# A change to a kernel

A Trainium2 kernel in raw Bass. Each change is traced through the code before it is run; then its result is given, and at the end why.

## The inputs

From the reference program:

~~~python
D_MODEL = 2048
BATCH = 1
SEQ = 256
DEPTH = 2
N_MIXERS = 2
N_S5 = (DEPTH + 1) // 2
N_DSA = DEPTH // 2
S5_GROUP = 16
S5_GROUPS = D_MODEL // S5_GROUP
S5_STATE = 64
DT_MIN = 0.001
DT_MAX = 0.1
N_HEADS = 16
HEAD_DIM = D_MODEL // N_HEADS
IDX_HEADS = 16
IDX_DIM = 64
TOPK_MAX = 256
Q_BLOCK = 128
ROPE_THETA = 10000.0
DSA_IN = 3 * D_MODEL + IDX_HEADS * IDX_DIM + IDX_HEADS + IDX_DIM
D_FF = ((8 * D_MODEL // 3 + 255) // 256) * 256
ALPHA = (2.0 * DEPTH) ** 0.25
BETA = (8.0 * DEPTH) ** -0.25
LN_EPS = 1e-5
kernel_name = "hybrid_s5_dsa_deepnorm_adaln"
_drawn_inputs = setup_inputs
def setup_inputs(seed: int = 0) -> dict:
    key = jax.random.key(seed)
    ks = jax.random.split(key, 24)
    f32 = jnp.float32
    D = D_MODEL
    def nrm(k, shape, scale):
        return jax.random.normal(k, shape, f32) * scale
    x = nrm(ks[0], (BATCH, SEQ, D), 1.0)
    c = nrm(ks[1], (BATCH, D), 1.0)
    positions = (jax.random.randint(ks[2], (BATCH, 1), 0, 4096) + jnp.arange(SEQ)[None, :]).astype(jnp.int32)
    ada_w = nrm(ks[3], (DEPTH, D, 6 * D), 0.1 * D ** -0.5)
    ada_b = nrm(ks[4], (DEPTH, 6 * D), 0.01)
    ln_g = 1.0 + nrm(ks[5], (DEPTH, 2, D), 0.02)
    ln_b = nrm(ks[6], (DEPTH, 2, D), 0.02)
    s5_in_w = nrm(ks[7], (N_S5, D, D), D ** -0.5)
    n_idx = jnp.arange(S5_STATE, dtype=f32)
    s5_a_re = -0.5 * jnp.exp(nrm(ks[8], (N_S5, S5_GROUPS, S5_STATE), 0.05))
    s5_a_im = math.pi * n_idx + nrm(ks[9], (N_S5, S5_GROUPS, S5_STATE), 0.05)
    s5_log_dt = jax.random.uniform(ks[10], (N_S5, S5_GROUPS), f32, math.log(DT_MIN), math.log(DT_MAX))
    s5_b_re = nrm(ks[11], (N_S5, S5_GROUPS, S5_STATE, S5_GROUP), (2 * S5_GROUP) ** -0.5)
    s5_b_im = nrm(ks[12], (N_S5, S5_GROUPS, S5_STATE, S5_GROUP), (2 * S5_GROUP) ** -0.5)
    s5_c_re = nrm(ks[13], (N_S5, S5_GROUPS, S5_GROUP, S5_STATE), S5_STATE ** -0.5)
    s5_c_im = nrm(ks[14], (N_S5, S5_GROUPS, S5_GROUP, S5_STATE), S5_STATE ** -0.5)
    s5_d = nrm(ks[15], (N_S5, D), 1.0)
    s5_glu_w = nrm(ks[16], (N_S5, D, 2 * D), D ** -0.5)
    s5_glu_w = s5_glu_w.at[:, :, :D].multiply(BETA)
    s5_glu_b = nrm(ks[17], (N_S5, 2 * D), 0.01)
    dsa_in_w = nrm(ks[18], (N_DSA, D, DSA_IN), D ** -0.5)
    dsa_out_w = nrm(ks[19], (N_DSA, D, D), BETA * D ** -0.5)
    ffn_w_in = nrm(ks[20], (DEPTH, D, 2 * D_FF), D ** -0.5)
    ffn_w_out = nrm(ks[21], (DEPTH, D_FF, D), BETA * D_FF ** -0.5)
    return {"x": x, "c": c, "positions": positions, "ada_w": ada_w, "ada_b": ada_b,
            "ln_g": ln_g, "ln_b": ln_b, "s5_in_w": s5_in_w, "s5_a_re": s5_a_re, "s5_a_im": s5_a_im,
            "s5_log_dt": s5_log_dt, "s5_b_re": s5_b_re, "s5_b_im": s5_b_im, "s5_c_re": s5_c_re,
            "s5_c_im": s5_c_im, "s5_d": s5_d, "s5_glu_w": s5_glu_w, "s5_glu_b": s5_glu_b,
            "dsa_in_w": dsa_in_w, "dsa_out_w": dsa_out_w, "ffn_w_in": ffn_w_in, "ffn_w_out": ffn_w_out}
def setup_inputs(seed=0):
    import zlib
    import numpy as np
    out = dict(_drawn_inputs(seed))
    spreads = {}
    factors = {'ada_b': 4.95,
     's5_a_re': 64.0,
     's5_a_im': 36.584,
     's5_log_dt': 37.856,
     's5_b_re': 48.496,
     's5_b_im': 51.208,
     's5_c_re': 49.584,
     's5_c_im': 49.576,
     's5_glu_b': 8.0}
    for name, (base, spread) in spreads.items():
        noise = np.random.default_rng([zlib.crc32(name.encode()), seed]).standard_normal(out[name].shape)
        drawn = base * np.exp(spread * noise) if base else spread * noise
        out[name] = __import__('jax').numpy.asarray(drawn.astype(out[name].dtype))
    for name, factor in factors.items():
        out[name] = (out[name] * factor).astype(out[name].dtype)
    return out
~~~

## The kernel

This version passes the check below. Parts that the changes do not touch are left out, as marked.

~~~python
from contextlib import ExitStack
import numpy as np
import concourse.bass as bass
from concourse import mybir
F32 = mybir.dt.float32
F32R = mybir.dt.float32r
I32 = mybir.dt.int32
ALU = mybir.AluOpType
ACT = mybir.ActivationFunctionType
AXX = mybir.AxisListType.X
ds = bass.ds
P = 128
SEQ = 256
TOK = SEQ // P
D = 2048
KT = D // P
# ... lines 17 to 29 left out
NB = 512
UK = 2
KEY_K = 8
KEY_W = IDX_HEADS + IDX_DIM
RING = 4
CW = 1024
HALVES = D // CW
AW = 512
AU = D // P
VUNITS = HALVES * AU
FRONT = 2 * VUNITS
# ... lines 41 to 47 stand in the diff
G = D // AW
STREAM = [(0, 0, 3 * D, None, 2 * KT), (G, 0, 5 * D, 1, None), (2 * G, 1, 2 * D, 0, None), (3 * G, 1, 0, None, 4 * KT),
          (5 * G, 1, 3 * D, None, 6 * KT), (7 * G, 1, 5 * D, 1, None)]
# ... lines 51 to 53 left out
PIECES = ((0, 0), (1, 0), (0, HALF), (1, HALF))
# ... lines 55 to 65 left out
    for at, dim in ((0, HD), (HD // 2, IDX_DIM)):
# ... lines 67 to 75 left out
def build(nc, x, c, positions, ada_w, ada_b, ln_g, ln_b, s5_in_w, s5_a_re, s5_a_im, s5_log_dt, s5_b_re, s5_b_im,
          s5_c_re, s5_c_im, s5_d, s5_glu_w, s5_glu_b, dsa_in_w, dsa_out_w, ffn_w_in, ffn_w_out, consts, out):
    ctx = ExitStack()
    with ctx:
# ... lines 80 to 93 left out
        ctx.enter_context(nc.sbuf_tensor("slab", [P, top[0] // 4], F32))
        def at(name, where, shape, dtype=F32, plus=0):
            return nc.alloc_sbuf_tensor_at(name, shape, dtype, offset=base + MAP[where] + plus)
# ... lines 97 to 107 left out
        grow = at("grow", "growA", [P, 2 * D])
        ada_raw = at("ada_raw", "ada_raw", [P, ARING, AW])
        ada_acc = at("ada_acc", "ada_acc", [P, 2, AW])
        brow = at("brow", "brow", [P, AW])
        acc_hi = at("acc_hi", "brow", [P, AW], F32R, plus=2 * K)
        diagonal = at("diagonal", "brow", [P, AW // P, P], plus=2 * K)
# ... lines 114 to 120 stand in the diff
        gate_bias = at("gate_bias", "stgB", [P, NB], plus=2 * K)
        lnrow = at("lnrow", "lnrow", [P, 2, 2, NB])
        glub = at("glub", "lnrow", [P, 2, NB])
        stg = [at("stgA", "stgA", [P, TOK, NB]), at("stgB", "stgB", [P, TOK, NB])]
# ... lines 125 to 210 left out
        PS = [ctx.enter_context(nc.psum_tensor("psA", [P, TOK, NB], F32)),
              ctx.enter_context(nc.psum_tensor("psB", [P, TOK, NB], F32))]
        T = ctx.enter_context(nc.psum_tensor("psT", [P, 2, NB], F32))
        M = ctx.enter_context(nc.psum_tensor("psM", [P, 2, NB], F32))
        keys = M[:, 0, SEQ:2 * SEQ].rearrange("p (t c) -> p t c", t=TOK)
        def sem(name):
            return ctx.enter_context(nc.semaphore(name))
        w_landed = [sem(f"w_landed{n}") for n in range(RING)]
        w_hi_ready, w_lo_ready, w_used = sem("w_hi_ready"), sem("w_lo_ready"), sem("w_used")
# ... lines 220 to 222 left out
        ada_used, brow_landed, chunk_summed, chunk_stored = (sem("ada_used"), sem("brow_landed"), sem("chunk_summed"),
                                                          sem("chunk_stored"))
        col_landed = [sem(f"col_landed{n}") for n in range(CRING)]
        rows_read, rows_turned, cols_added = sem("rows_read"), sem("rows_turned"), sem("cols_added")
        col_used, bias_landed, bias_ready = sem("col_used"), sem("bias_landed"), sem("bias_ready")
        ps_free = [sem("psA_free"), sem("psB_free")]
        T_full, T_hi, T_free = sem("T_full"), sem("T_hi"), sem("T_free")
        rope_ready, rows_landed, row_used = sem("rope_ready"), [sem("rows_landed0"), sem("rows_landed1")], sem("row_used")
        glub_landed, sigmoid_done = sem("glub_landed"), sem("sigmoid_done")
        xn_ready, scale_ready, h_hi, h_ready = sem("xn_ready"), sem("scale_ready"), sem("h_hi"), sem("h_ready")
        var_ready, std_ready = sem("var_ready"), sem("std_ready")
        gained, half_full, last_landed = sem("gained"), sem("half_full"), sem("last_landed")
        dve = sem("dve")
        const_ready, constants = sem("const_ready"), sem("constants")
        x_landed, in_landed, b_landed, cm_landed = sem("x_landed"), sem("in_landed"), sem("b_landed"), sem("cm_landed")
        pe_prep, act_prep, dve_prep = sem("pe_prep"), sem("act_prep"), sem("dve_prep")
        lam_ready, lam_turned, lam_spread, cmask_ready = sem("lam_ready"), sem("lam_turned"), sem("lam_spread"), sem("cmask_ready")
        c_turned, c_stored, bbar_ready, bbar_turned = sem("c_turned"), sem("c_stored"), sem("bbar_ready"), sem("bbar_turned")
# ... lines 241 to 246 stand in the diff
        diag_ready, x_scaled = sem("diag_ready"), sem("x_scaled")
        gbias_landed, gate_ready, gate_full, gate_done = sem("gbias_landed"), sem("gate_ready"), sem("gate_full"), sem("gate_done")
        idx_full, idx_relu, idx_read = sem("idx_full"), sem("idx_relu"), sem("idx_read")
        key_raw, key_turned = sem("key_raw"), sem("key_turned")
        lg_read = sem("lg_read")
        lg_full, lg_ready, exp_done, p_ready, pT_full, pT_ready, o_full, o_hi, o_ready = (
            sem("lg_full"), sem("lg_ready"), sem("exp_done"), sem("p_ready"), sem("pT_full"), sem("pT_ready"),
            sem("o_full"), sem("o_hi"), sem("o_ready"))
        out_ready, out_landed = sem("out_ready"), sem("out_landed")
        class Run:
            def __init__(self, kind, n, w, col, row=0, units=KT // UK, layer=0, part=0, ada=(), dense=None, before=None):
                self.kind, self.n, self.w, self.row, self.units = kind, n, w, row, units
                self.col = col
                self.step = 2 * NB if col[1] - col[0] == NB else NB
                self.layer, self.part, self.before = layer, part, before
                self.ada, self.dense = list(ada), dense
# ... lines 263 to 269 stand in the diff
        for layer in range(DEPTH):
            if layer == 1:
                runs += [Run("rope", 4, dsa_in_w[0], (0, NB), layer=1, dense=(22, 3, 4, 19), before="ln"),
                         Run("idx", 1, dsa_in_w[0], (3 * D, 3 * D + NB), layer=1, ada=[(0, 1, 25)]),
                         Run("ki", 1, dsa_in_w[0], (3 * D + IDX_HEADS * IDX_DIM, 0), units=KT // KEY_K, layer=1),
                         Run("v", 2, dsa_in_w[0], (2 * D, 2 * D + NB), layer=1, dense=(26, 1, 6, 0)),
                         Run("z", 2, dsa_out_w[0], (0, NB), layer=1, part=2, ada=[(0, 1, 27)], before="attention")]
            done = 0
            for part, n in enumerate(parts):
                ada = [[[(1, 4, 5)], [], []], [[(1, 4, 28)], [], []]][layer][part]
                dense = [[None, (10, 5, 5, 0), (17, 4, 5, 0)], [None, None, None]][layer][part]
                z_ada = [[[(0, 2, 8)], [(0, 2, 15)], []], [[(0, 1, 31)], [], []]][layer][part]
                runs += [Run("ff", n, ffn_w_in[layer], (done * NB, D_FF + done * NB), layer=layer, part=part, ada=ada,
                             dense=dense, before="ln" if part == 0 else None),
# ... lines 284 to 291 left out
        unit = turn = hs = aT_parts = norms = 0
# ... lines 293 to 311 left out
        UNITS, TURNS, NORMS = unit, turn, norms
        AHEAD = RING - 1
        def splits_last(r):
            return r is runs[-1] or runs[runs.index(r) + 1].before == "ln"
        def whole(r, i, s):
            return r is glu and i + s == 0
# ... lines 318 to 324 left out
        for r in runs:
            for i in range(r.n):
                for n in range(r.per):
# ... lines 328 to 331 left out
                    slot = min(range(2 * RING if split(r, i, n // r.units) else RING), key=lambda k: (held[k], -k))
# ... lines 333 to 348 left out
        def filled_to(r):
            return r.unit + r.n * r.per if r is s5_in or splits_last(r) else UNITS
# ... lines 351 to 362 left out
        def ada_units(r, i, n):
            if r.dense:
                return [(r.dense[0] + c, k) for c, k in ada_spread(r, i, n)]
            q = chunk_of(r, i)
            return [(q, k) for k in ada_at(n, r.per)] if q is not None else []
        def ada_ended(r, i, n, later):
            if r.dense:
                at_ = i * r.per + n - later
                return [r.dense[0] + c for c, k in ada_spread(r, 0, at_) if k == AU - 1] if at_ >= 0 else []
            q = chunk_of(r, i)
            return [q] if q is not None and n == r.per - 5 + later else []
        def col_place(a):
            if a < FRONT:
                half, n = divmod(a, VUNITS)
                return n % 2, n // 2, half
            v, n = divmod(a, VUNITS)
# ... lines 379 to 386 stand in the diff
        def col_tile(a):
            n = col_slot(a)[0]
            return col_raw[0][:, n] if n < RING else col_raw[n // 2 - 1][:, n % 2]
        def col_tenant(a):
            return max((b for b in range(a) if col_slots[b] == col_slots[a]), default=-1)
        def glu_after(n):
# ... lines 393 to 399 stand in the diff
        def heads_by(step):
            first = min(max(3 * (step - WEIGH_AT), 0), IDX_HEADS)
# ... lines 402 to 419 left out
        def closing(r, i):
            if i:
                return r, i - 1
            before = runs.index(r) - 1
# ... lines 424 to 427 left out
            last = closing(r, i)
            return last if last and n == (READ_AT if last[0] is key_run else 3) else None
# ... lines 430 to 437 stand in the diff
        block = ctx.enter_context(nc.Block())
        @block.sync
        def _(sp):
            sp.dma_start(cst[:], consts).then_inc(in_landed, 16)
            sp.dma_start(cdn[0:KT], c.rearrange("b (t p) -> (b t) p", p=P)).then_inc(in_landed, 16)
            sp.dma_start(cdn[KT:2 * KT], s5_d.rearrange("b (t p) -> (b t) p", p=P)).then_inc(in_landed, 16)
            sp.dma_start(parn[0:64], ln_g.rearrange("i j (t p) -> (i j t) p", p=P)).then_inc(in_landed, 16)
            sp.dma_start(parn[64:128], ln_b.rearrange("i j (t p) -> (i j t) p", p=P)).then_inc(in_landed, 16)
            sp.dma_start(a_re[:], s5_a_re[0]).then_inc(in_landed, 16)
            sp.dma_start(a_im[:], s5_a_im[0]).then_inc(in_landed, 16)
            sp.dma_start(ldt[:], s5_log_dt[0].rearrange("(g o) -> g o", o=1)).then_inc(in_landed, 16)
            for row, c0 in ((0, 0), (32, 3 * D)):
                for layer in range(DEPTH):
                    sp.dma_start(biasn[64 * layer + row:64 * layer + row + 32],
                                 ada_b[layer, c0:c0 + 2 * D].rearrange("(a p) -> a p", p=P)).then_inc(bias_landed, 16)
            sp.dma_start(pos_i[:], positions.rearrange("b (a p) -> p (b a)", p=P), allow_slow_non_contiguous=True).then_inc(in_landed, 16)
# ... lines 454 to 461 stand in the diff
            def col_unit(a):
                v, k, half = col_place(a)
                c0 = (D, 0, 2 * D, 4 * D, 3 * D)[v] + half * CW
                if col_tenant(a) >= 0:
# ... lines 466 to 476 stand in the diff
                                 r.w[row:row + KEY_K * P, col:col + KEY_W].rearrange("(k p) n -> p k n", p=P)
                                 ).then_inc(w_landed[slot], 16)
                    return
                row = r.row + k * UK * P
                sp.dma_start(w_raw[:, slot], r.w[row:row + UK * P, col:col + NB].rearrange("(k p) n -> p k n", p=P)
                             ).then_inc(w_landed[slot], 16)
# ... lines 483 to 486 left out
            sp.dma_start(Bnat[0][:], s5_b_re[0]).then_inc(b_landed, 16)
            sp.dma_start(Bnat[1][:], s5_b_im[0]).then_inc(b_landed, 16)
            for a in range(MIXED):
                col_unit(a)
                if a == 3:
                    for ri, src in ((0, s5_c_re), (1, s5_c_im)):
# ... lines 493 to 499 stand in the diff
                    sp.wait_ge(w_lo_ready, n - RING + 1)
# ... lines 501 to 506 stand in the diff
                        m = a - FRONT
# ... lines 508 to 517 stand in the diff
                        if whole(r, i, n // r.units):
# ... lines 519 to 532 stand in the diff
                                    sp.wait_ge(w_used, product(r, 0, 0))
                                ada_unit(q_, k)
                        if q is not None:
                            if i == 1 and n == 0 and r.before == "ln":
                                sp.wait_ge(w_used, product(r, 0, 0))
# ... lines 538 to 540 left out
            for n in range(4 * TOK):
                t, chunk = divmod(n, 4)
                sp.wait_ge(out_ready, n + 1)
                sp.dma_start(out.rearrange("b (a p) d -> p (b a) d", p=P)[:, t, chunk * NB:(chunk + 1) * NB],
                             xz[:, t, chunk * NB:(chunk + 1) * NB]).then_inc(out_landed, 16)
            sp.wait_ge(out_landed, 16 * 4 * TOK)
# ... lines 547 to 614 left out
        def _(act):
            sent = [0]
            def hi_unit(u):
                act.wait_ge(w_landed[u % RING], ((rounded(u) - 1) // RING + 1) * 16)
                if tenants[u] >= 0:
                    act.wait_ge(w_used, tenants[u] + 1)
                elif slots[u] >= RING:
                    act.wait_ge(s5_done, 8)
                if key_run.unit <= u < key_run.unit + key_run.per:
                    nc.scalar.activation(key_flat(high(u)), key_flat(w_raw[:, u % RING]), ACT.Copy).then_inc(w_hi_ready, 1)
                else:
                    nc.scalar.activation(high(u), w_raw[:, u % RING], ACT.Copy).then_inc(w_hi_ready, 1)
                sent[0] = u + 1
            def hi_to(place, most, end):
                for u in ready_at(sent[0], place, most, end):
                    hi_unit(u)
# ... lines 631 to 664 left out
            def make_h(g):
                act.wait_ge(scale_ready, g // 2 + 1)
                act.wait_ge(T_full, s5_in.hturn + g + 1)
                if g >= 2:
                    act.wait_ge(h_ready, s5_in.h0 + g - 1)
                for j in range(4):
                    k = 4 * g + j
                    ins = nc.scalar.activation(staged[g % 2][:, j], T[:].rearrange("p a (b t) -> p (a b) t", t=SEQ)[:, j],
                                               ACT.Identity, scale=scol[:, k:k + 1], bias=bcol[:, k:k + 1])
                ins.then_inc(T_free, 1)
            def h_high(g):
                act.wait_ge(T_free, s5_in.hturn + g + 1)
                nc.scalar.activation(hT_hi[:, 4 * g:4 * g + 4], staged[g % 2][:], ACT.Copy).then_inc(h_hi, 1)
# ... lines 678 to 683 left out
                stored(Btab[0], n, b_turned, b_stored)
            for n in range(8):
# ... lines 686 to 695 stand in the diff
            def half_h(r, t, g):
                if t + g == 0:
                    act.wait_ge(scale_ready, r.norm + 3)
                act.wait_ge(T_full, r.hturn + 4 * t + g + 1)
# ... lines 700 to 708 left out
                nc.scalar.activation(hT_hi[:, 4 * g:4 * g + 4, t * P:(t + 1) * P], h32, ACT.Copy).then_inc(h_hi, 1)
            def across(r):
                new = next_of(r)
                finish(r, r.n - 1, 0)
                end = r.unit + r.n * r.per
# ... lines 714 to 744 left out
            def gelu(n):
                half, tok = PIECES[n][0], slice(n // 2 * P, n // 2 * P + P)
# ... lines 747 to 784 left out
            def attention():
                A = TOK * HEADS
                for a in range(A + 3):
                    if 2 <= a < A + 2:
# ... lines 789 to 791 left out
                        nc.scalar.activation(probT[:, b % 2, 0:N], T[:, b % 2, 0:N], ACT.Copy).then_inc(pT_ready, 1)
# ... lines 793 to 799 left out
                    if a >= 6 and a % 4 == 2:
                        g = (a - 6) // 4
                        t, h = divmod(4 * g, HEADS)
                        act.wait_ge(o_full, g + 1)
# ... lines 804 to 812 stand in the diff
                    nc.scalar.activation(stg[0][:], PS[0][:], ACT.Silu).then_inc(ps_free[0], 1)
                if r.kind == "glu" and s == 0:
                    act.wait_ge(ps_free[0], r.use[0] + i + 1)
                    nc.scalar.activation(stg[0][:], stg[0][:], ACT.Sigmoid).then_inc(sigmoid_done, 1)
                if r.kind == "v":
                    nc.scalar.activation(v[:, :, cols(i, s)], PS[s][:], ACT.Copy).then_inc(ps_free[s], 1)
                if r.kind == "ki":
                    act.wait_ge(w_used, product(r, 0, 0))
                    nc.scalar.activation(kiT[0:r.width], M[0:r.width, 0, 0:SEQ], ACT.Copy).then_inc(key_raw, 1)
            def turned(r, i, s):
                if r.kind == "u":
                    if i + s == 2:
                        act.wait_ge(chunk_summed, EARLY)
                    read_T(r, i, s, uT[:, i * 8 + s * 4:i * 8 + s * 4 + 4])
                if r.kind == "rope":
                    read_T(r, i, s, qkT[:, i * 8 + s * 4:i * 8 + s * 4 + 4])
                if r.kind == "idx":
                    if s == 0:
                        act.wait_ge(row_used, 4 * (NORMS - 1))
                    read_T(r, i, s, qiT[:, 4 * s:4 * s + 4])
                if r.kind == "ff" and s == 1:
# ... lines 834 to 842 stand in the diff
                if r.before == "s5":
                    s5()
# ... lines 845 to 862 stand in the diff
                        if split(r, i, n // r.units):
                            continue
                        if n == 0 and last:
                            finish(*last, last[0].blocks - 1)
# ... lines 867 to 874 stand in the diff
                        if r.kind == "v":
                            relu_heads(i * r.per + n)
                        if r.blocks == 2 and n == r.units + 3:
                            turned(r, i, 0)
# ... lines 879 to 888 stand in the diff
            chain = [0]
            def link(ins):
# ... lines 891 to 894 left out
            def lo_unit(u):
                vec.wait_ge(w_hi_ready, rounded(u))
                if key_run.unit <= u < key_run.unit + key_run.per:
                    V.tensor_tensor(key_flat(low(u)), key_flat(w_raw[:, u % RING]), key_flat(high(u)).bitcast(F32), ALU.subtract
                                    ).then_inc(w_lo_ready, 1)
                else:
                    V.tensor_tensor(low(u), w_raw[:, u % RING], high(u).bitcast(F32), ALU.subtract).then_inc(w_lo_ready, 1)
                sent[0] = u + 1
            def lo_to(place, most, end):
                for u in ready_at(sent[0], place, most, end):
                    lo_unit(u)
            def ada_unit(q, k):
# ... lines 907 to 922 left out
            def store_chunk(q):
# ... lines 924 to 944 left out
            def front_columns(half):
                vec.wait_ge(rows_turned, half + 1)
                turned = M[:, 1].rearrange("p (b j r) -> p j b r", b=4, r=32)[:, :, :, 0]
# ... lines 948 to 1066 left out
            def h_low(g):
                vec.wait_ge(h_hi, s5_in.h0 + g + 1)
                V.tensor_tensor(hT_lo[:, 4 * g:4 * g + 4].rearrange("p a t -> p (a t)"),
                                staged[g % 2][:].rearrange("p a t -> p (a t)"),
                                hT_hi[:, 4 * g:4 * g + 4].rearrange("p a t -> p (a t)").bitcast(F32), ALU.subtract
                                ).then_inc(h_ready, 1)
            def half_lo(r, t, g):
                vec.wait_ge(h_hi, r.h0 + 4 * t + g + 1)
                tok = slice(t * P, (t + 1) * P)
# ... lines 1076 to 1111 left out
            def across(r):
                new = next_of(r)
                finish(r, r.n - 1, 0)
                end = r.unit + r.n * r.per
# ... lines 1116 to 1169 left out
            def states(slot):
                now, before = streams(slot), streams(slot - 1) if slot else []
                for j, (h, f) in enumerate(now):
# ... lines 1173 to 1176 left out
                    width = f.stop - f.start
# ... lines 1178 to 1331 left out
            def finish(r, i, s):
# ... lines 1333 to 1345 left out
                if r.kind == "glu":
                    vec.wait_ge(w_used, product(r, i, s))
                    if s == 0:
                        vec.wait_ge(glub_landed, i * 32 + 32)
                    V.tensor_tensor(stg[s][:], PS[s][:], glub[:, s].unsqueeze(1).to_broadcast([P, TOK, NB]), ALU.add
                                    ).then_inc(ps_free[s], 1)
                if r.kind == "glu" and s == 1:
                    vec.wait_ge(ps_free[1], full)
                    link(V.tensor_tensor(stg[1][:], stg[0][:], stg[1][:], ALU.mult))
                    c = slice(i * NB, (i + 1) * NB)
                    link(V.tensor_tensor(xz[:, :, c], xz[:, :, c], stg[1][:], ALU.add))
# ... lines 1357 to 1362 stand in the diff
                    V.tensor_tensor(stg[1][:], stg[0][:], PS[1][:], ALU.mult).then_inc(ps_free[1], 1)
                if r.kind in ("rope", "idx"):
                    heads, half, table = (4, 64, "h") if r.kind == "rope" else (8, 32, "i")
                    rope(r, i, s, heads, half, table).then_inc(rope_ready, 1)
            def turned(r, i, s):
                if r.kind == "ff" and s == 1:
                    vec.wait_ge(T_hi, r.aT0 + i + 1)
                    V.tensor_tensor(aT_lo[:, 4 * i:4 * i + 4].rearrange("p a t -> p (a t)"), T[:].rearrange("p a t -> p (a t)"),
                                    aT_hi[:, 4 * i:4 * i + 4].rearrange("p a t -> p (a t)").bitcast(F32), ALU.subtract
                                    ).then_inc(T_free, 1)
            for r in runs:
                if r.before == "s5":
                    s5()
                elif r.before == "attention":
# ... lines 1377 to 1394 stand in the diff
                        if split(r, i, n // r.units):
                            continue
                        if n == 0 and last:
                            finish(*last, last[0].blocks - 1)
                        if r.blocks == 2 and n == r.units:
# ... lines 1400 to 1421 left out
        def _(pe):
            MM = nc.tensor.matmul
# ... lines 1424 to 1433 left out
            def sum_chunk(q):
                if q:
                    pe.wait_ge(chunk_stored, q)
                if q in (0, EARLY):
                    pe.wait_ge(cols_added, 5 if q else 4)
                if q >= EARLY:
                    pe.wait_ge(acc_split, q - EARLY + 1)
                    MM(M[:, 1], ones[:], acc_hi[:], start=True, stop=False)
                    ins = MM(M[:, 1], ones[:], acc_lo[q % 2][:], start=False, stop=True)
                else:
                    pe.wait_ge(ada_used, (q + 1) * AU)
                    for j in range(AW // P):
                        ins = MM(M[:, 1, j:j + 1], ada_sum(q)[:, j * P:(j + 1) * P], ones[:, 0:1].bitcast(F32), start=True, stop=True)
                ins.then_inc(chunk_summed, 1)
# ... lines 1448 to 1477 left out
            def turn_x(r, g):
                turn_T(r.hturn + g + 1, [(x_landed, 16)], lambda t, j: xz[:, t, g * NB + j * P:g * NB + (j + 1) * P])
# ... lines 1480 to 1551 left out
            pe.wait_ge(scaled_ready, 1)
# ... lines 1553 to 1555 left out
            pe.wait_ge(scaled_ready, 2)
# ... lines 1557 to 1562 left out
            turn_row(0, M[:, 1], front_row[:, 0])
            pe.wait_ge(lam_spread, 1)
            turn_x(s5_in, 0)
# ... lines 1566 to 1589 stand in the diff
                    pe.wait_ge(chunk_stored, EARLY)
                if n < 2:
                    for s in range(2):
                        pe.wait_ge(ps_free[s], s5_in.n)
# ... lines 1594 to 1630 left out
            def whole_products(k, t):
                tok = slice(t * P, (t + 1) * P)
                pe.wait_ge(gelu_done, 1 + 2 * t + k // 4)
                pe.wait_ge(raw_landed[k], 16)
                for kk in range(UK):
                    kt = k * UK + kk
                    ins = MM(PS[0][:, t], uT[:, kt, tok], glu_raw[k][:, kk], start=kt == 0, stop=kt == KT - 1)
                return ins
            def s5():
                at_ = [FRONT]
                def units(n):
# ... lines 1642 to 1701 left out
            def key_products(k, u, hi, lo):
                for kk in range(KEY_K):
                    kt = k * KEY_K + kk
# ... lines 1705 to 1749 left out
            def turn(r, i, s):
                if r.kind in ("u", "rope", "idx"):
                    ready = (ps_free[s], r.use[s] + i + 1) if r.kind == "u" else (rope_ready, r.roped + i * 2 + (s + 1))
                    turn_T(r.turn + i * r.turns + (s + 1), [ready], lambda t, j: stg[s][:, t, j * P:(j + 1) * P])
                if r.kind == "ff" and s == 1:
                    turn_T(r.turn + i + 1, [(ps_free[1], r.use[1] + i + 1)], lambda t, j: stg[1][:, t, j * P:(j + 1) * P])
                if r.kind == "ki":
                    pe.wait_ge(rope_ready, r.roped + 1)
                    pe.wait_ge(T_free, r.turn)
                    for t in range(TOK):
                        ins = nc.tensor.transpose(T[:, 0, t * P:(t + 1) * P], stg[0][:, t, 0:P], ident[:])
                    ins.then_inc(T_full, 1)
            def operands(r, i, s, k, t=None):
                if r.kind == "z" and r.before is None:
                    pe.wait_ge(T_free, ff_turn + k // 2 + 1)
                    return aT_hi, aT_lo
                if r.kind == "glu":
                    pe.wait_ge(s5_done, min(8, k + 1 + 8 * i))
                    return aT_hi, aT_lo
                elif r.before == "attention":
                    pe.wait_ge(o_ready, (TOK - 1) * HEADS // 4 + k // 2 + 1)
                elif r.before == "x":
                    pe.wait_ge(h_ready, r.h0 + k // 2 + 1)
# ... lines 1773 to 1785 stand in the diff
                u, i = product(r, r.n - 1, 0), r.n - 1
                pe.wait_ge(ps_free[1], r.use[1] + i)
                for t in range(TOK):
                    for k in range(r.units):
# ... lines 1790 to 1794 left out
                        if t == 1:
                            ins.then_inc(w_used, 1)
# ... lines 1797 to 1800 left out
                pe.wait_ge(ps_free[0], new.use[0])
                for t in range(TOK):
                    for k in range(new.units):
# ... lines 1804 to 1809 left out
                        if t == 0:
                            pe.wait_ge(w_lo_ready, rounded(new.unit + k))
                        ins = products(new, 0, k, t, new.unit + k, *operands(new, 0, 0, k, t))
                        if t == 1:
# ... lines 1814 to 1825 stand in the diff
                        s, k = divmod(n, r.units)
                        if split(r, i, s) or whole(r, i, s):
                            continue
                        read = read_before(r, i, n)
                        if read:
# ... lines 1831 to 1838 stand in the diff
                            pe.wait_ge(ps_free[s], r.use[s] + i)
                        pe.wait_ge(w_lo_ready, rounded(u + n))
                        hi, lo = operands(r, i, s, k)
                        if r is key_run:
                            ins = key_products(k, u + n, hi, lo)
# ... lines 1844 to 1846 left out
                        ins.then_inc(w_used, 1)
# ... lines 1848 to 1876 left out
~~~

## The check

Each version is built for the chip and then run in the instruction-level simulator with its race detector on. The run must end, and the outputs must be finite and agree with the reference within bounds. A version can fail by a data race, a semaphore race, a deadlock, NaN or inf, wrong values, a read of memory that it has not written, or a refusal by the build. The simulator fills memory that was never written with NaN and refuses most reads of bytes that still belong to an earlier tile.

## Change 1, to the kernel above

~~~diff
--- before.py
+++ after.py
@@ -41,7 +41,7 @@
 COLS = 4 * VUNITS
 CRING = 8
 X_AT = 28
-MIXED = FRONT - AU
+MIXED = FRONT - 24
 STATE_RING = 7
 EARLY = 2
 ARING = 8
@@ -114,7 +114,8 @@
         acc_lo = [at(f"acc_lo{n}", "ada_acc", [P, AW], F32R, plus=n * 2 * K) for n in range(2)]
         col_raw = [at("col_raw0", "w_raw", [P, 4, CW]), at("col_raw1", "growA", [P, 2, CW]), at("col_raw2", "stgA", [P, 2, CW])]
         late_row = at("late_row", "stgB", [P, NB])
-        early_raw = [at("early_raw0", "growA", [P, 4, AW]), at("early_raw1", "more", [P, 4, AW])]
+        early_raw = at("early_raw", "growA", [P, 4, AW])
+        partial = at("partial", "more", [P, 2, TOK, NB])
         early_acc = at("early_acc", "uT", [P, EARLY, AW], plus=12 * K)
         Ddiag = at("Ddiag", "more", [P, KT, P])
         gate_row = at("gate_row", "stgB", [P, NB])
@@ -241,6 +242,7 @@
         bdiag_ready, b_turned, b_stored = sem("bdiag_ready"), sem("b_turned"), sem("b_stored")
         scaled_ready, scaled_turned, scaled_stored = sem("scaled_ready"), sem("scaled_turned"), sem("scaled_stored")
         pair_full, pair_masked, c_scaled = sem("pair_full"), sem("pair_masked"), sem("c_scaled")
+        part_free, part_added = [sem("part_free0"), sem("part_free1")], sem("part_added")
         bu_full, bu_read_act, bu_read_dve = sem("bu_full"), sem("bu_read_act"), sem("bu_read_dve")
         rec, y_full, gelu_done, g_hi, s5_done = (
             sem("rec"), sem("y_full"), sem("gelu_done"), sem("g_hi"), sem("s5_done"))
@@ -263,7 +265,7 @@
                 self.blocks = 1 if kind == "ki" else 2
                 self.per = self.blocks * units
                 self.width = IDX_HEADS + IDX_DIM if kind == "ki" else NB
-        s5_in = Run("u", 2, s5_in_w[0], (0, NB), dense=(0, EARLY, 4, 10), before="x")
+        s5_in = Run("u", 2, s5_in_w[0], (0, NB), dense=(0, EARLY, 4, 16), before="x")
         glu = Run("glu", 4, s5_glu_w[0], (D, 0), dense=(EARLY, 3, 13, 9), before="s5")
         runs = [s5_in, glu]
         parts = [4, 4, 3]
@@ -379,8 +381,12 @@
             k, half = divmod(n, HALVES)
             return v, k, half
         col_slots = [a % CRING if a < MIXED else CRING // 2 + a % (CRING // 2) for a in range(FRONT)]
-        beside = (4, 4, 4, 2, 2, 0, 0, 0)
-        crossed = [(k, s) for k in range(6) for s in range(2)] + [(6, 0), (7, 0), (6, 1), (7, 1)]
+        beside = (0, 2, 2, 2, 2, 2, 2, 2, 2, 2, 2, 2, 2, 0, 0, 0)
+        closing_early = [(0, 0), (0, 1), (1, 0), (1, 1), (2, 0), (3, 0), (2, 1), (3, 1)]
+        placed = [(1, k, s) for k, s in closing_early]
+        placed += [(0, k, s) for k in range(4) for s in range(2)]
+        placed += [(0, k + 4, s) for k, s in closing_early]
+        placed += [(1, k, s) for s in range(2) for k in range(4, 8)]
         col_slots += [m % STATE_RING for m in range(COLS - FRONT)]
         def col_slot(a):
             return col_slots[a], 16 * col_slots[:a + 1].count(col_slots[a])
@@ -393,7 +399,7 @@
             return max(a for a in range(COLS) if col_slots[a] == n) + 1
         def ada_tile(q, k):
             if q < EARLY:
-                return early_raw[k % ARING // 4][:, k % 4]
+                return early_raw[:, k % 4]
             return ada_raw[:, k % ARING]
         def ada_sum(q):
             return early_acc[:, q] if q < EARLY else ada_acc[:, q % 2]
@@ -430,8 +436,8 @@
         def closes(r):
             return r is runs[-1] or bool(runs[runs.index(r) + 1].before)
         def product(r, i, s):
-            if r is s5_in and i + s == 0:
-                return r.unit + crossed.index((r.units - 1, 0)) + 1
+            if r is s5_in:
+                return placed.index((i, r.units - 1, s)) + 1
             return r.unit + i * r.per + (s + 1) * r.units
         def cols(i, s):
             return slice(i * (2 * NB) + s * NB, i * (2 * NB) + s * NB + NB)
@@ -454,8 +460,9 @@
             def ada_unit(q, k):
                 chunk0, layer, c0, _, _ = streamed(q)
                 u = q * AU + k
-                if u >= ARING:
-                    sp.wait_ge(ada_used, u - ARING + 1)
+                ring = 4 if q < EARLY else ARING
+                if u >= ring:
+                    sp.wait_ge(ada_used, u - ring + 1)
                 sp.dma_start(ada_tile(q, k),
                              ada_w[layer, k * P:(k + 1) * P, c0 + (q - chunk0) * AW:c0 + (q - chunk0 + 1) * AW]
                              ).then_inc(ada_landed[k % ARING], 16)
@@ -466,11 +473,11 @@
                     sp.wait_ge(col_used, col_tenant(a) + 1)
                 sp.dma_start(col_tile(a), ada_w[0, k * P:(k + 1) * P, c0:c0 + CW]).then_inc(col_landed[col_slot(a)[0]], 16)
             def w_unit(r, i, n):
+                slot = (r.unit + i * r.per + n) % RING
                 s, k = divmod(n, r.units)
-                if r is s5_in and i == 0:
-                    k, s = crossed[n]
+                if r is s5_in:
+                    i, k, s = placed[n]
                 col = r.col[s] + i * r.step
-                slot = (r.unit + i * r.per + n) % RING
                 if r is key_run:
                     row = r.row + k * KEY_K * P
                     sp.dma_start(key_tile(w_raw[:, slot]),
@@ -493,7 +500,7 @@
                         sp.dma_start(Cnat[ri][:], src[0].rearrange("(t g) q n -> (g q) t n", g=8)).then_inc(cm_landed, 16)
                 if a == X_AT:
                     sp.dma_start(xz[:], x.rearrange("b (a p) d -> p (b a) d", p=P)).then_inc(x_landed, 16)
-            for n in range(8):
+            for n in range(len(placed)):
                 if n < RING:
                     sp.wait_ge(col_used, MIXED - CRING + n + 1)
                 else:
@@ -501,6 +508,11 @@
                 w_unit(s5_in, 0, n)
                 for a in range(MIXED + sum(beside[:max(0, n - 1)]), MIXED + sum(beside[:n])):
                     col_unit(a)
+                if n >= 2:
+                    for q_, k in ada_units(s5_in, 0, n - 2):
+                        if q_ + k == 0:
+                            sp.wait_ge(col_used, FRONT)
+                        ada_unit(q_, k)
             for r in runs:
                 if r is glu:
                     for a in range(FRONT, COLS):
@@ -508,10 +520,10 @@
                         if m < RING:
                             sp.wait_ge(w_lo_ready, glu.unit - RING + m + 1)
                         elif m == RING:
-                            sp.wait_ge(ada_used, EARLY * AU - ARING // 2)
+                            sp.wait_ge(ada_used, EARLY * AU)
                         col_unit(a)
                     sp.wait_ge(bu_full, 8)
-                for i in range(r.n):
+                for i in range(r.n if r is not s5_in else 0):
                     q = chunk_of(r, i)
                     for n in range(r.per):
                         u = r.unit + i * r.per + n
@@ -519,14 +531,12 @@
                             raw_unit(n)
                         elif r is glu and i == 0 and n < r.units + RING:
                             sp.wait_ge(col_used, glu_after(n - r.units))
-                        elif u >= 8:
+                        else:
                             sp.wait_ge(w_lo_ready, rounded(u - RING))
-                        if u >= 8 and not whole(r, i, n // r.units):
+                        if not whole(r, i, n // r.units):
                             w_unit(r, i, n)
                         if r.dense and i * r.per + n >= 2:
                             for q_, k in ada_units(r, 0, i * r.per + n - 2):
-                                if q_ + k == 0:
-                                    sp.wait_ge(col_used, FRONT)
                                 if r is glu and (q_, k) == (EARLY, 0):
                                     sp.wait_ge(y_full, len(PIECES))
                                 if r.before == "ln" and (q_, k) == (r.dense[0], 0):
@@ -686,10 +696,13 @@
                 stored(Btab[1], n, scaled_turned, scaled_stored)
             read_row(0)
             make_h(0)
+            act.wait_ge(pair_full, 4)
+            act.wait_ge(scaled_ready, 2)
+            h_high(0)
+            hi_unit(0)
             make_h(1)
-            act.wait_ge(pair_full, 4)
-            h_high(0)
             h_high(1)
+            hi_unit(1)
             def std(norm, t):
                 act.wait_ge(var_ready, TOK * norm + t + 1)
                 nc.scalar.activation(rstd[:, t, 1:2], rstd[:, t, 0:1], ACT.Sqrt).then_inc(std_ready, 1)
@@ -804,9 +817,9 @@
                         nc.scalar.activation(hT_hi[:, h:h + 4, t * P:(t + 1) * P],
                                              M[:, g % 2].rearrange("p (h t) -> p h t", t=P), ACT.Copy).then_inc(o_hi, 1)
             def finish(r, i, s):
-                if r.kind in ("u", "v") or (r.kind == "ff" and s == 0):
+                if (r.kind == "u" and i == 0) or r.kind == "v" or (r.kind == "ff" and s == 0):
                     act.wait_ge(w_used, product(r, i, s))
-                if r.kind == "u":
+                if r.kind == "u" and i == 0:
                     nc.scalar.activation(stg[s][:], PS[s][:], ACT.Copy).then_inc(ps_free[s], 1)
                 if r.kind == "ff" and s == 0:
                     act.wait_ge(ps_free[1], r.use[1] + i)
@@ -834,9 +847,9 @@
                     read_T(r, i, 0, aT_hi[:, 4 * i:4 * i + 4], hi=True)
                 if r.kind == "ki" and s == 0:
                     read_T(r, i, 0, kiT[:])
-            def skip_diagonals():
-                act.wait_ge(ada_used, EARLY * AU)
-                for f in range(KT):
+            def skip_diagonals(s):
+                act.wait_ge(part_added, s + 1)
+                for f in range(8 * s, 8 * s + 8):
                     ins = nc.scalar.activation(Ddiag[:, f], ident[:], ACT.Copy, scale=dcol[:, f:f + 1])
                 ins.then_inc(diag_ready, 1)
             for r in runs:
@@ -845,18 +858,24 @@
                 elif r.before == "attention":
                     attention()
                 if r is s5_in:
-                    act.wait_ge(c_scaled, 2)
-                    hi_to(0, AHEAD, UNITS)
-                    for n in range(r.per):
-                        if n == 14:
-                            finish(r, 0, 0)
-                        hi_to(n, 2, UNITS)
-                        if n == 3:
+                    for n in range(len(placed)):
+                        if n in (6, 8):
+                            act.wait_ge(w_used, n)
+                            s = (n - 6) // 2
+                            nc.scalar.activation(partial[:, s], PS[s][:], ACT.Copy).then_inc(part_free[s], 1)
+                        if n in (product(r, 0, 0), product(r, 0, 1)):
+                            finish(r, 0, n // product(r, 0, 1))
+                        hi_to(n, 2, filled_to(r))
+                        if n == 13:
                             read_row(1)
-                        if n in (4, 6):
-                            make_h(n // 2)
-                            h_high(n // 2)
-                for i in range(r is s5_in, r.n):
+                        if n in (14, 15):
+                            make_h(n - 12)
+                            h_high(n - 12)
+                        if n in (25, 27, 31):
+                            turned(r, *((0, 0), (0, 1), (1, 0))[(n - 25) // 2 if n < 31 else 2])
+                        if n == 30:
+                            skip_diagonals(0)
+                for i in range(r.n if r is not s5_in else 0):
                     u = r.unit + i * r.per
                     last = closing(r, i)
                     for n in range(r.per):
@@ -867,8 +886,6 @@
                         if r.blocks == 2 and n == r.units:
                             finish(r, i, 0)
                         hi_to(u + n, 2, filled_to(r))
-                        if r is s5_in and n == 1:
-                            turned(r, 0, 0)
                         read = read_before(r, i, n)
                         if read:
                             turned(*read, read[0].blocks - 1)
@@ -879,10 +896,10 @@
                 if splits_last(r):
                     across(r)
                 elif closes(r):
-                    if r is s5_in:
-                        skip_diagonals()
                     finish(r, r.n - 1, r.blocks - 1)
                     turned(r, r.n - 1, r.blocks - 1)
+                    if r is s5_in:
+                        skip_diagonals(1)
         @block.vector
         def _(vec):
             V = nc.vector
@@ -1357,6 +1374,13 @@
                     for t in range(TOK):
                         ins = V.bn_stats(stats[:, t, i], xz[:, t, c])
                     link(ins)
+                if r.kind == "u" and i == 1:
+                    vec.wait_ge(w_used, product(r, i, s))
+                    vec.wait_ge(T_full, r.turn + s + 1)
+                    vec.wait_ge(part_free[s], 1)
+                    V.tensor_tensor(stg[s][:], PS[s][:], partial[:, s], ALU.add).then_inc(ps_free[s], 1)
+                    vec.wait_ge(ps_free[s], r.n)
+                    vec.sem_inc(part_added, 1)
                 if r.kind == "ff" and s == 1:
                     vec.wait_ge(ps_free[0], r.use[0] + i + 1)
                     vec.wait_ge(w_used, product(r, i, 1))
@@ -1377,18 +1401,22 @@
                     attention()
                 if r is s5_in:
                     h_low(0)
+                    vec.wait_ge(scaled_turned, 8)
+                    lo_unit(0)
                     h_low(1)
-                    vec.wait_ge(scaled_turned, 8)
-                    lo_to(0, AHEAD, UNITS)
-                    for n in range(r.per):
-                        lo_to(n, 2, UNITS)
-                        if n == 4:
+                    for n in range(len(placed)):
+                        if n == product(r, 1, 0):
+                            finish(r, 1, 0)
+                        lo_to(n, 2, filled_to(r))
+                        if n == 14:
                             front_columns(1)
-                        if n in (5, 7):
-                            h_low((n - 1) // 2)
+                        if n in (15, 16):
+                            h_low(n - 13)
                         for c, kk in ada_units(r, 0, n):
                             ada_unit(c, kk)
-                for i in range(r is s5_in, r.n):
+                        for c in ada_ended(r, 0, n, 4):
+                            store_chunk(c)
+                for i in range(r.n if r is not s5_in else 0):
                     u = r.unit + i * r.per
                     last = closing(r, i)
                     for n in range(r.per):
@@ -1566,24 +1594,34 @@
             col_units(VUNITS, VUNITS + 4)
             turn_x(s5_in, 1)
             col_units(VUNITS + 4, MIXED)
-            def crossing():
+            def projection():
+                r = s5_in
                 pe.wait_ge(pair_masked, 4)
-                for n in range(s5_in.per):
-                    k, s = crossed[n]
-                    if 0 < n < 8:
+                pe.wait_ge(scaled_stored, 8)
+                for n, (i, k, s) in enumerate(placed):
+                    if 0 < n < len(beside):
                         col_units(MIXED + sum(beside[:n - 1]), MIXED + sum(beside[:n]))
                     if n == 2:
-                        turn_x(s5_in, 2)
-                    if n == 6:
+                        turn_x(r, 2)
+                    if n == 14:
                         pe.wait_ge(cols_added, 2)
                         turn_row(1, M[:, 1], front_row[:, 1])
-                    if n == 8:
-                        turn_x(s5_in, 3)
+                    if n == 15:
+                        turn_x(r, 3)
+                    if n in (25, 27, 31):
+                        turn(r, *((0, 0), (0, 1), (1, 0))[(n - 25) // 2 if n < 31 else 2])
+                    if n in (8, 9):
+                        pe.wait_ge(part_free[s], 1)
+                    if i == 1 and k == 4:
+                        pe.wait_ge(ps_free[s], 1)
                     pe.wait_ge(w_lo_ready, n + 1)
-                    hi, lo = operands(s5_in, 0, s, k)
+                    hi, lo = operands(r, i, s, k)
+                    begin, end = (0, KT) if i == 0 else (0, KT // 2) if n < 8 else (KT // 2, KT)
                     for t in range(TOK):
-                        ins = products(s5_in, s, k, t, n, hi, lo)
+                        ins = products(r, s, k, t, n, hi, lo, begin, end)
                     ins.then_inc(w_used, 1)
+                    for c in ada_ended(r, 0, n, 2):
+                        sum_chunk(c)
             def inputs(n):
                 pe.wait_ge(T_free, s5_in.turn + min(4, n // 2 + 1 if n != 1 else 4))
                 if n == 1:
@@ -1773,13 +1811,13 @@
                 elif r.before == "ln":
                     pe.wait_ge(h_ready, r.h0 + 4 * (TOK - 1 if t is None else t) + k // 2 + 1)
                 return hT_hi, hT_lo
-            def products(r, s, k, t, u, hi, lo):
+            def products(r, s, k, t, u, hi, lo, begin=0, end=None):
                 tok = slice(t * P, (t + 1) * P)
                 for kk in range(UK):
                     kt = k * UK + kk
                     for m, (a_, b_) in enumerate(((hi, high(u)), (hi, low(u)), (lo, high(u)))):
-                        ins = MM(PS[s][:, t, 0:r.width], a_[:, kt, tok], b_[:, kk, 0:r.width], start=kt == 0 and m == 0,
-                                 stop=k == r.units - 1 and kk == UK - 1 and m == 2)
+                        ins = MM(PS[s][:, t, 0:r.width], a_[:, kt, tok], b_[:, kk, 0:r.width], start=kt == begin and m == 0,
+                                 stop=kt == (end or r.units * UK) - 1 and m == 2)
                 return ins
             def across(r):
                 new = next_of(r)
@@ -1814,12 +1852,12 @@
                             ins.then_inc(w_used, 1)
             for r in runs:
                 if r is s5_in:
-                    crossing()
+                    projection()
                 elif r.before == "s5":
                     s5()
                 elif r.before == "attention":
                     attention()
-                for i in range(r is s5_in, r.n):
+                for i in range(r.n if r is not s5_in else 0):
                     u = r.unit + i * r.per
                     last = closing(r, i)
                     for n in range(r.per):
@@ -1831,8 +1869,6 @@
                             turn(*read, read[0].blocks - 1)
                         if n == 1 and last and last[0] is key_run:
                             turn_keys()
-                        if r is s5_in and n == 1:
-                            turn(r, 0, 0)
                         if s == 1 and k == 3:
                             turn(r, i, 0)
                         if k == 0 and r.use[s] + i:
~~~

### Trace

1. The hunks in order.
 - `MIXED` goes from 48 to 40.
 - `early_raw` shrinks to 4 slots on growA. `partial` (8 KiB) is new on "more", shared with `Ddiag`.
 - New semaphores: `part_free[2]`, `part_added`.
 - s5_in's dense tuple changes its last entry from 10 to 16.
 - `beside` gets new values and `placed` is new; `ada_tile` and `product` follow.
 - SP: ring of 4 for early ada, `w_unit` by `placed`, 32 projection trips, and a new wait before the late column units.
 - ACT: h and hi units start earlier, `partial` copies, `turned` moved, `skip_diagonals(s)` split.
 - DVE: finishes i=1 by adding `partial`.
 - PE: `projection` replaces `crossing`; `products` gets `begin`/`end`.

2. Index check. KT=16, units=8, per=16, so s5_in has 32 units. `placed` is: n=0..7 → i=1, k 0..3; n=8..15 → i=0, k 0..3; n=16..23 → i=0, k 4..7; n=24..27 → (1, 4..7, 0); n=28..31 → (1, 4..7, 1). `product` gives 22, 24, 28 and 32 for (0,0), (0,1), (1,0), (1,1). `beside` sums to 24 = 64−40, so the columns close at FRONT.

3. PSUM groups. Do partial sums get mixed? n<8 has begin 0, end 8: s=0 stops at n=5, s=1 at n=7. ACT waits `w_used` 6, then 8, copies `PS[s]`, and increments `part_free[s]`. PE at n=8 (s=0) and n=9 (s=1) waits for that. The i=0 groups run kt 0..15. ACT's `finish` at 22 and 24 frees them, and PE at n=24 and n=28 waits `ps_free[s]` 1. The last groups start at kt=8. Each (s,t) is its own 2 KiB bank, so, as the Trainium skill's PSUM page has it, a start flag clears only its own bank and quadrants. Closed by these waits.

4. DVE add. `V.tensor_tensor(stg[s][:], PS[s][:], partial[:, s], ALU.add)` has one PSUM input and one SBUF input, which is legal. It waits `T_full` r.turn+s+1, so turn(0,s) has read `stg[s]` before the overwrite. `ps_free[s]` reaches 2 before `part_added` is raised, so the sequencer increment is not early.

5. `Ddiag` over `partial`. `Ddiag[0:8]` is 4 KiB, exactly `partial[:,0]`; the second half is `partial[:,1]`. `act.wait_ge(part_added, s + 1)` orders each half after its read. `diag_ready` now reaches 2 where it reached 1; its waiter is left out, so whether the second half is awaited directly is undecided.

6. Deadlock around h. PE turns group 2 at n=2, ACT makes it at n=14 after `scale_ready` 2 from `front_columns(1)` (DVE n=14), and that needs PE's `turn_row` at n=14, after the last columns at n=13. PE n=15 turns group 3 after ACT n=14. PE n=16 needs h group 2 (DVE n=15), n=20 needs group 3 (DVE n=16). No cycle in the printed lines; `ready_at` is left out.

7. Early column loads. Unit n<4 waits `col_used` 33+n; the last columns in w_raw slots 0..3 are 32..35. Columns 40 to 63 use slots 4..7, each with its tenant wait. `early_raw` on growA starts after `col_used` FRONT. Closed by those waits.

8. Late columns on SP, after the 32 trips: a=64 onward, m=a−64, slots m%7. m=0..3 wait `w_lo_ready` glu.unit−4+m+1, that is 29..32. m=4 waits `ada_used` 32. m=5 and m=6 have no wait but the tenant one in `col_unit`. For a=70, m=6, slot 6, `col_tile` gives `col_raw[2][:, 0]`: 4 KiB at stgA. `stg[0]` is [P,2,512] F32 at stgA, also 4 KiB. They are the same bytes.

9. Who still uses `stg[0]` then? DVE writes the i=1 result into it at trip n=28, and PE reads it in `turn(r, 1, 0)`, now issued at n=31 (`if n in (25, 27, 31)`). Does any SP wait cover that read? Tenant of slot 6: the last front column with 4+a%4=6 is 62, so `col_used` 63, reached at PE n=13. `ada_used` 32 comes from the DVE's ada units, which do not wait for this turn. `w_lo_ready` 32 is the low split of unit 31.

10. Could lo(31) depend on that turn? Its high split waits `w_landed` and `w_used` for its tenant; even the latest possible tenant, unit 30, gives only `w_used` 31, and PE issues that product before the n=31 turn. On ACT, `hi_to(31)` precedes `turned(r,1,0)`, and none of its other waits up to there comes from the turn (`part_added` 1 at n=30 comes from DVE's finish). On DVE, `finish(r,1,0)` and `lo_to` wait for `T_full` r.turn+1, i.e. turn(0,0), not turn(1,0), which would be r.turn+3. So nothing SP has waited on includes the turn.

11. Was this ordered before? There, turn(r,1,0) came at s==1, k==3, that is unit 27, ahead of that unit's product. With ring 4 the high split of unit 31 would wait for unit 27's release, so `w_lo_ready` 32 would cover the turn; slot choice is partly left out, but this explains the old code. Moving the turn to n=31 removes that chain, and the changed wait (`EARLY * AU`) protects only growA.

12. Correction check: could an earlier column of the same loop block SP? m=0..3 have tenants 32..35 and m=4,5 have tenants in the front columns, all long finished. SP can issue a=70 right after `w_lo_ready` 32 and `ada_used` 32, while PE may still be on earlier units. DMA and PE share no order except semaphores, and the Trainium skill's overview says engines synchronize only through semaphores.

13. Weighing. The DMA of column 70 writes `stg[0]` with nothing ordering it after PE's transpose read of the i=1, s=0 result. That absence holds on every schedule, so the race detector is expected to report it, ahead of any wrong value. The `diag_ready` doubt in step 5 is later and only possible. Forecast: a data race on stgA.

Verdict before the run: it fails with a data race (chance of passing: 10 in 100).

### Result

The version failed with a data race.

~~~text
RaceCondition: Single-core race (core 0)
WRITE(col_raw2_70) without proper synchronization with prior op READ(stgA_80) which is PE instruction #730, but this WRITE is only synchronized with PE instructions through #689. The current op is SDMA packets on HWDGE queue of SP (qSPDynamicHW) engines 0,1,2,3,4,5,6,7,8,9,10,11,12,13,14,15 (#152 on engine 0).
Prior Instruction I-13713 :  PE Matmult wait:S[T_free]>=6 out=[dt.float32@psT_set:[[1024, 128], [1, 128]]] in=[dt.float32@ident_82_set:[[128, 128], [1, 128]], dt.float32@stgA_80_set:[[1024, 128], [1, 128]]] start_tensor_calc=True stop_tensor_calc=True is_transpose=True tile_size=(128, 128) tile_position=(0, 0) 
Current Instruction I-469 :  SP DMACopy wait:S[col_used]>=63 out=[dt.float32@col_raw2_70_set:[[2048, 128], [1, 1024]]] in=[dt.float32@in_ada_w_set+4722688:[[12288, 128], [1, 1024]]] queue=qSPDynamicHW mode=Copy oob_is_err=True cce_op=AluOpType.bypass single_packet=False ant_dge_precooked=True  update:S[col_landed6]+=16
~~~

## Trying a fix

Steps 8 to 11 found this fault: `col_raw2_70` overwrites `stgA_80` while PE #730, in `turn(r, 1, 0)`, may still read it; the write's ordering stops at #689. SP needs T_full at `s5_in.turn + 3` before m = 6, the first late column in that slot.

~~~diff
--- before.py
+++ after.py
@@ -522,4 +522,6 @@
                         elif m == RING:
                             sp.wait_ge(ada_used, EARLY * AU)
+                        elif m == STATE_RING - 1:
+                            sp.wait_ge(T_full, s5_in.turn + 3)
                         col_unit(a)
                     sp.wait_ge(bu_full, 8)
~~~

T_full at `s5_in.turn + 3` marks the end of the third projection turn, so column 70 follows every transpose of that tile. SP has issued all 32 projection units by then, and no printed wait before that turn needs column 70, so no deadlock is expected. Later reuse of slot 6 has its tenant wait. The main remaining risk is the left-out waiter of `diag_ready`, though later ACT signals likely cover the second half of `Ddiag`. Chance of passing: 77 in 100.

The patched version passed the check.

The run confirms that no fault remains under this check with the added wait; the patched version was not run on a chip. It cures the fault. `turn_T` is left out, so that `T_full` counts turns is read from the printed waits and from the increment in the `ki` branch of `turn`. What it gives up is some overlap: SP holds column 70 and the DMAs behind it until that turn ends. The forecast's word on `diag_ready` guessed at left-out lines.

## Why change 1 failed

The rule that decides the case comes from the Trainium skill's overview page: engines order one another only through semaphores. A DMA into bytes that another engine reads therefore needs a wait that follows the read. Before the change the wait on `w_lo_ready` likely gave that order, through a product issued behind the turn. On hardware the result could be wrong too: ada weights could replace part of u before PE reads it.

The trace in hindsight. The forecast before the run was right, and steps 8 to 10 decided it. Step 8's overlap stands when recounted: 2·512·4 and 1024·4 are both 4096 bytes per partition, at the same start.

Step 10 is loose where it says that `lo_to` waits for `T_full`: the printed `lo_unit` waits only for `w_hi_ready`, and it merely follows `finish(r, 1, 0)` in the DVE's order. Its conclusion does not change. Step 1 speaks of a new wait before the late column units; the printed wait on `ada_used` was already there, and the change only raises its count from 28 to 32, as step 11 has it.

Step 6 left `ready_at` unseen, and step 11 rested on slot choice that is partly left out. The patched version's pass shows that neither the `diag_ready` doubt of step 5 nor the trip order of step 6 makes this check fail.

To carry over. When a change moves an engine's read of a buffer later, list every write by a DMA or another engine that next fills those bytes, under any name, and check that a semaphore wait, direct or through a chain, orders it after the read at its new place.
